# A change to a kernel

A Trainium2 kernel in Tile. Each change is traced through the code before it is run; then its result is given, and at the end why.

## The inputs

From the reference program:

~~~python
D_MODEL = 1024
BATCH = 1
SEQ = 512
DEPTH = 1
DEC_BATCH = 1
DEC_SEQ = 64
PAST_LEN = 256
CHUNK = 64
ML_HEADS = 4
ML_DHEAD = D_MODEL // ML_HEADS
ML_WIDTH = ML_HEADS * ML_DHEAD
CONV_W = 4
ATT_HEADS = 16
ATT_DHEAD = D_MODEL // ATT_HEADS
ATT_WIDTH = ATT_HEADS * ATT_DHEAD
BAND_CHUNKS = 8
MAX_REL = 128
D_FF = ((8 * D_MODEL) // 3 + 127) // 128 * 128
ALPHA = (2.0 * DEPTH) ** 0.25
BETA = (8.0 * DEPTH) ** -0.25
LN_EPS = 1e-5
NEG_INF = -1e30
SEG_SIZES = (ML_WIDTH,) * 4 + (ML_HEADS,) * 2 + (ATT_WIDTH,) * 3 + (D_MODEL,) * 2
SPLIT_IDX = [int(s) for s in np.cumsum(SEG_SIZES)[:-1]]
IN_WIDTH = int(sum(SEG_SIZES))
kernel_name = 'hybrid_streaming_mlstm_bandattn_step'
~~~

The reference program's inputs, by name, type and shape:

~~~text
x_prompt: float32 [1, 512, 1024]
x_sample: float32 [1, 64, 1024]
state_ml_conv: float32 [1, 1, 3, 2048]
state_ml_C: float32 [1, 1, 4, 256, 256]
state_ml_n: float32 [1, 1, 4, 256]
state_ml_m: float32 [1, 1, 4]
cache_att_k: float32 [1, 1, 256, 16, 64]
cache_att_v: float32 [1, 1, 256, 16, 64]
w_in: float32 [1, 1024, 9224]
b_ml_i: float32 [1, 4]
b_ml_f: float32 [1, 4]
ml_conv_w: float32 [1, 4, 2048]
ml_conv_b: float32 [1, 2048]
ml_norm_g: float32 [1, 1024]
att_rel_bias: float32 [1, 16, 257]
w_ml_proj: float32 [1, 1024, 1024]
w_att_proj: float32 [1, 1024, 1024]
w_out: float32 [1, 1024, 1024]
ffn1_w_gu: float32 [1, 1024, 5632]
ffn1_w_down: float32 [1, 2816, 1024]
ffn2_w_gu: float32 [1, 1024, 5632]
ffn2_w_down: float32 [1, 2816, 1024]
ln1_g: float32 [1, 1024]
ln1_b: float32 [1, 1024]
ln2_g: float32 [1, 1024]
ln2_b: float32 [1, 1024]
ln3_g: float32 [1, 1024]
ln3_b: float32 [1, 1024]
~~~

## The kernel

This version passes the check below. Parts that the changes do not touch are left out, as marked.

~~~python
import heapq
from collections import deque
from contextlib import ExitStack, nullcontext
import concourse.bass as bass
import concourse.tile as tile
from concourse import mybir
from concourse.masks import make_identity
from concourse._compat import with_exitstack
F32 = mybir.dt.float32
F32R = mybir.dt.float32r
I32 = mybir.dt.int32
AF = mybir.ActivationFunctionType
ALU = mybir.AluOpType
PSUM = bass.MemoryType.PSUM
P = 128
NP_ = 512
NS = 64
T = NP_ + NS
D = 1024
KT = D // P
FF = 2816
FT = FF // P
# ... lines 23 to 33 left out
C_HIST = 136
NCOL = 184
class Order:
# ... lines 37 to 43 left out
    def later(self, dt, fn):
        self.seq += 1
        heapq.heappush(self.heap, (self.now + dt, self.seq, fn))
    def pop(self):
        t, _, fn = heapq.heappop(self.heap)
# ... lines 49 to 70 left out
def tile_layer(ctx: ExitStack, tc: tile.TileContext, ins, outs):
    nc = tc.nc
    PE, ACT, DVE, POOL, SP = nc.tensor, nc.scalar, nc.vector, nc.gpsimd, nc.sync
    ctx.enter_context(tc.manual_schedule(engines={mybir.EngineType.PE}))
    od = Order()
    HALVES, BLOCKS = list(HALVES_[0]), list(BLOCKS_[0])
    later = od.later
    const = ctx.enter_context(tc.tile_pool(name="const", bufs=1))
    wpool = ctx.enter_context(tc.tile_pool(name="wpool", bufs=2))
    slots = ctx.enter_context(tc.tile_pool(name="slots", bufs=24))
    psum = ctx.enter_context(tc.tile_pool(name="psum", bufs=4, space=PSUM))
    dram = ctx.enter_context(tc.tile_pool(name="dram", bufs=1, space=bass.MemoryType.DRAM))
    uid = [0]
    def hot(off):
        def wrap(fn):
            def run(*a, **k):
                with tc.high_priority(offset=off):
                    return fn(*a, **k)
            return run
        return wrap
    def nm(s):
        uid[0] += 1
        return f"{s}_{uid[0]}"
    def slot(dt, pool=None, tag="s", **kw):
        return (pool or slots).tile([P, T], dt, tag=tag, name=nm(tag), **kw)
    def away(s):
        return dram.tile([P, T], F32, name=nm(s))
# ... lines 98 to 117 left out
    def tt(out, a, b, op, eng=None):
        return (eng or DVE).tensor_tensor(out, a, b, op=op)
    def stt(out, a, s, b, op0, op1):
        return DVE.scalar_tensor_tensor(out=out, in0=a, scalar=s, in1=b, op0=op0, op1=op1)
    def ts(out, a, s1, s2, op0, op1=None, eng=None):
        kw = {} if op1 is None else {"op1": op1}
        return (eng or DVE).tensor_scalar(out=out, in0=a, scalar1=s1, scalar2=s2, op0=op0, **kw)
    def pround(out, in_):
        return ts(out, in_, 1.0, 0.0, ALU.mult, ALU.add, eng=POOL)
    def blank(out, like, behind=None):
        with tc.issue_after(behind.ins) if behind is not None else nullcontext():
            ts(out, like, 0.0, 0.0, ALU.mult, ALU.add, eng=POOL)
# ... lines 130 to 139 left out
    FILL = ((), (), (), (60, 61, 62))
# ... lines 141 to 150 left out
    def add_lo(lo, hi, src):
        act(lo, f(hi), scale=-1.0)
        return POOL.dma_start(lo, src, accum_op=ALU.add)
    def early(pool, key, group):
        c = [k for k, _ in plan].index(key)
        raw = wpool.tile([P, 1024], F32, tag="wr", name=nm("wr"), bufs=2)
        SP.dma_start(raw, plan[c][1])
        hi, lo = parts[c] = tuple(pool.tile([P, 1024], F32R, tag=t, name=nm(t), bufs=len(group)) for t in ("eh", "el"))
# ... lines 159 to 161 left out
    def split_ds(c):
        what = plan[c][0][2]
        hi = wpool.tile([P, 1024], F32R, tag="wh", name=nm("wh"), bufs=NWB)
        lo = wpool.tile([P, 1024], F32R, tag="wl", name=nm("wl"), bufs=NWB)
# ... lines 166 to 174 left out
        elif what == "u":
            own = plan[c][0][0] == "dsap" and plan[c][0][1] > 0
            room = lambda: (slot(F32, opool[0], "o") if own else slot(F32))[:, :512]
            q = ds["q"] = [room() for _ in range(2)]
            ds["r"] = [room() for _ in range(2)] if own else [q[1]] * 2
# ... lines 180 to 249 left out
    def take(key):
        c = wst["taken"]
        assert plan[c][0] == key, (plan[c][0], key)
# ... lines 253 to 255 left out
        assert c in parts
        later(300, pump)
        return c
    def done(c):
        del parts[c]
        wst["used"] -= plan[c][0] not in EARLY + EARLY1
        later(50, pump)
    NORMAL = (((0,), (0,)), ((0,), (1,)))
# ... lines 264 to 276 left out
    def gemm(tiles, xs, cbs, passes=NORMAL, tags=None):
        ids = {}
        pss = {}
        last = {}
        for p, (tl, _) in enumerate(passes):
            for t in tl:
                last[t] = p
        for p, (tl, hl) in enumerate(passes):
            nch = len(tiles[tl[0]])
            k0 = 0
            for c in range(nch):
                for t in tl:
                    if (t, c) not in ids:
                        ids[t, c] = take(tiles[t][c][0])
                nk = tiles[tl[0]][c][1]
                for i in range(nk):
                    k = k0 + i
                    ww = slice(i * P, (i + 1) * P)
                    st, sp = k == 0, c == nch - 1 and i == nk - 1
                    for t in tl:
                        wh, wl = parts[ids[t, c]]
                        for hf in hl:
                            if (t, hf) not in pss:
                                pss[t, hf] = bank(tags[t] if tags else "mm")
                            xh, xl = xs.get(k, hf)
                            o = pss[t, hf][:, :HALVES[hf][1]]
                            mm(o, wh[:, ww], hs(xh, hf), st, False)
                            mm(o, wh[:, ww], hs(xl, hf), False, sp and wl is None)
                            if wl is not None:
                                mm(o, wl[:, ww], hs(xh, hf), False, sp)
                            od.tick()
                for t in tl:
                    if last[t] == p:
                        done(ids[t, c])
                k0 += nk
            for t in tl:
                for hf in hl:
                    cbs[t](hf, pss[t, hf][:, :HALVES[hf][1]])
# ... lines 315 to 336 left out
    def one(key):
        return [[(key, KT)]]
# ... lines 339 to 342 left out
    def plan_ffn(n):
        for j in range(CL[n]):
            for e in range(2):
                plan.append(((f"gu{n}", j, e), ins[f"w_gu{n}"][e * FT + j]))
        stops.append(len(plan))
        order = [(j, c) for c in range(3) for j in range(2)]
        for j in DS:
            order += [(j + 1, 0), (j + 1, 2)] + [(j, x) for x in "autb"] + [(j, 0), (j, 2)]
        order += [(j, c) for j in (*range(LAST[n], KT), *range(LAST[n], KT)) for c in range(3)]
        for j, c in order:
            if c in ("a", "u"):
                plan.append(((f"ds{n}", j, c), ins[f"w_dn{n}"][j + (c == "u")][:, KT * P:2 * KT * P]))
                continue
            if c in ("t", "b"):
                plan.append(((f"ds{n}", j, c), None))
                continue
            k0, nk = DC[c]
            plan.append(((f"dn{n}", j, c), ins[f"w_dn{n}"][j][:, k0 * P:(k0 + nk) * P]))
    def plan_in(cols_):
        for c in cols_:
            plan.append((("in", c), w_in[c]))
    plan_ffn(1)
    plan_in((48, 40, 32))
    plan.append(("if", ins["w_if"]))
    plan_in((59,))
    stops.append(len(plan))
    for j in range(1, KT):
        plan_in((*((49,) if j == 1 else ()), 40 + j, 32 + j))
    plan_in((*range(64, 70), 58))
    for j in range(0, KT, 2):
# ... lines 373 to 379 stand in the diff
    plan_ffn(2)
    stops.append(len(plan))
    wst["stop"] = stops[0]
    X = Act([(slot(F32R), slot(F32R)) for _ in range(KT)])
    first = ExitStack()
    fpool = first.enter_context(tc.tile_pool(name="first", bufs=1, side="right", reuse_waits="tile"))
    w0 = fpool.tile([P, 3, 1024], F32, name="w0")
    xr = [slot(F32) for _ in range(KT)]
    for c in range(3):
        parts[c] = tuple(wpool.tile([P, 1024], F32R, tag=t, name=nm(t), bufs=NWB) for t in ("wh", "wl"))
# ... lines 390 to 406 left out
    cols = const.tile([P, NCOL], F32, name="cols")
    SP.dma_start(cols, ins["cols"])
    one_ = const.tile([P, P], F32, name="one")
    POOL.memset(one_, 1.0)
# ... lines 411 to 414 left out
    POOL.memset(mhalf, -0.5)
    ones_d = const.tile([P, P], F32, name="ones_d")
    POOL.memset(ones_d, 1.0 / D)
    onec = const.tile([P, 1], F32, name="onec")
    POOL.memset(onec, 1.0 / D)
    def ccol(i):
        return cols[:, i:i + 1]
    idle = bank()
    for _ in range(WARM):
        PE.matmul(idle[:, 0:P], one_, one_, start=True, stop=True)
    def split_x(hf, k):
        hi, lo = X.p[k]
# ... lines 427 to 442 left out
    with tc.issue_after(prev.ins):
        act(ones_r, one_, scale=1.0 / P)
    first.close()
    def rsqrt_cols(pool, v, n, tag):
        y = pool.tile([P, n], F32, tag=tag, name=nm(tag))
        return y, POOL.tensor_tensor(y, v, mhalf[:, :n], op=ALU.pow)
    class Norm:
        def __init__(self, xs, scale, eps, gi, final=None, keep=False, away=None):
            self.away = away
            self.xs, self.scale, self.eps, self.gi, self.final, self.keep = xs, scale, eps, gi, final, keep
            self.stack = ExitStack()
            lp = self.lp = self.stack.enter_context(tc.tile_pool(name=nm("ln"), bufs=1, reuse_waits="tile"))
            self.c0, self.s1, self.s2 = slot(F32, lp, "c0"), slot(F32, lp, "s1"), slot(F32, lp, "s2")
# ... lines 456 to 460 left out
        def cb(self, j):
            return lambda hf, ps: self.collect(j, hf, ps)
        def half(self, j, hf):
            if j not in self.d:
                self.d[j] = slot(F32)
            return hs(self.d[j], hf)
        def fetch(self, j, eng):
            self.d[j] = slot(F32)
            eng.dma_start(self.d[j], self.away[j])
        def residual(self, j, hf):
# ... lines 471 to 473 left out
            if self.away is not None:
                stt(dh, dh, self.scale, hs(self.c0, hf), ALU.mult, ALU.subtract)
# ... lines 476 to 478 left out
            stt(dh, hs(f(xh), hf), self.scale, hs(self.c0, hf), ALU.mult, ALU.subtract)
            stt(dh, hs(f(xl), hf), self.scale, dh, ALU.mult, ALU.add)
            self.prepared.add((j, hf))
        def collect(self, j, hf, ps):
            dh = self.half(j, hf)
            if j == 0:
                if self.away is not None:
                    stt(dh, dh, self.scale, ps, ALU.mult, ALU.add)
                else:
                    xh, xl = self.xs.p[j]
                    stt(dh, hs(f(xh), hf), self.scale, ps, ALU.mult, ALU.add)
                    stt(dh, hs(f(xl), hf), self.scale, dh, ALU.mult, ALU.add)
                self.prepared.add((j, hf))
                later(2800, lambda: self.shift(hf, dh))
            else:
# ... lines 494 to 499 left out
                if j < KT - 1 and (self.away is None or j + 1 not in DS):
                    self.residual(j + 1, hf)
        def whole(self, j):
            d = self.d[j]
            stt(d, d, self.scale, self.c0, ALU.mult, ALU.subtract)
# ... lines 505 to 516 left out
        def shift(self, hf, dh):
            n = HALVES[hf][1]
            cp = bank()
            dr = self.lp.tile([P, 320], F32R, tag="dr", name=nm("dr"))[:, :n] if self.away is None else \
# ... lines 521 to 529 left out
            if self.away is not None and hf == 1:
                for j in range(2, LAST[1]):
                    later(600 if j < 4 else 12000, lambda j=j: self.whole(j))
        def moments(self, j, hf, dh):
# ... lines 534 to 541 left out
            if j == KT - 1 and self.away is not None:
                wst["behind"] = last
            if j == KT - 1:
                later(L_JOINT if hf and self.away is not None else L_STATS, lambda: self.stats(hf))
# ... lines 546 to 550 left out
        def stats(self, hf):
# ... lines 552 to 565 left out
            later(L_MEAN, lambda: self.centre(hf, bc, power))
            later(J_SPREAD if hf and self.away is not None else L_SPREAD, lambda: self.spread(hf, dg))
# ... lines 568 to 574 left out
        def rows(self):
            self.gb = [slot(F32)[:, :512] for _ in range(4)]
# ... lines 577 to 579 left out
        def turned(self, hf, dh, sq):
# ... lines 581 to 594 left out
            with tc.high_priority(offset=HOT):
                m = self.lp.tile([P, 3], F32, tag="m2", name=nm("m"), bufs=2)
                act(m[:, :nb], st[:, 0:nb])
                rs, _ = self.rsqrt(hf, st)
            z = {}
            for q in range(2):
                for b in range(nb):
                    z[b, q] = slot(F32)[:, :512]
# ... lines 603 to 607 left out
        def centre(self, hf, bc, power):
            mb = hs(self.c0, hf)
            act(mb, bc)
            with tc.issue_after(power.ins):
                for j in range(KT):
                    dh = hs(self.d[j], hf)
                    tt(dh, dh, mb, ALU.subtract, POOL if j in CP else DVE)
        def spread(self, hf, dg):
            rb = bank()[:, :HALVES[hf][1]]
            mm(rb, one_, dg, True, True)
            for j in range(KT):
                later(860 * j, lambda j=j: self.apply(j, hf, rb))
        def apply(self, j, hf, rb):
            if (j, 1) not in self.prepared:
                later(300, lambda: self.apply(j, hf, rb))
# ... lines 623 to 628 left out
            if self.final is None:
                if self.out.p[j] is None:
                    self.out.p[j] = (slot(F32R), slot(F32R))
                hi, lo = self.out.p[j]
                if self.keep:
                    act(dh, dh, AF.Identity, bias=b_)
                    if self.away is None:
# ... lines 636 to 652 left out
    class Combos:
# ... lines 654 to 656 left out
        def tile(self):
            self.n += 1
            return slot(F32R, self.pool, "tx", bufs=self.nx) if self.n <= self.nx else slot(F32R)
        @hot(70)
        def put(self, n, i, ka, kb, room, behind=None):
            t, hi, lo = self.sums[2 * i + n], room(), room()
# ... lines 663 to 739 left out
        def tile(self):
            return slot(F32R)
# ... lines 742 to 901 left out
    class Columns(Units):
        def __init__(self, pairs, sinks, out, pool, wp, combos):
            super().__init__([(w_in[a], w_in[b]) for a, b in pairs], 0, pool, wp, combos)
            self.sinks, self.out = sinks, out
        def outputs(self, u):
            u["o"] = [slot(F32, self.out, "st", bufs=8) for _ in range(2)]
            for e, o in enumerate(u["o"]):
                u[f"{e + 1}1"], u[f"{e + 1}2"] = o[:, :HT_], o[:, HT_:]
        def third(self, u):
            pass
        def done11(self, u):
            pass
        def done21(self, u):
            act(u["21"], u["X"], scale=-1.0)
        def done(self, u):
            self.sinks[u["j"]](u["o"])
# ... lines 918 to 967 left out
    XD = [away("xd") for _ in range(KT)]
    def ffn(xs, n, gi, raw, final=None, prev=None):
        hh = {}
        with tc.tile_pool(name=nm("hr"), bufs=FT, side="right", reuse_waits="tile") as hr, \
                tc.tile_pool(name=nm("h0"), bufs=2 * NH0, side="right", reuse_waits="tile") as h0, ExitStack() as wstack:
            lastact = []
            def gate_cb(j):
                def cb(hf, ps):
# ... lines 976 to 979 left out
            def up_cb(j):
                def cb(hf, ps):
# ... lines 982 to 988 left out
            un = GateUp(n, j0, hr, None, None, combos)
            def weights():
                un.wp = wstack.enter_context(tc.tile_pool(name=nm("sw"), bufs=1, side="right", reuse_waits="tile"))
# ... lines 992 to 1011 left out
            with wstack, tc.tile_pool(name=nm("st"), bufs=1, side="right", reuse_waits="tile") as un.tp, \
                    tc.tile_pool(name=nm("sx"), bufs=1, side="right", reuse_waits="tile") as sx:
# ... lines 1014 to 1038 left out
                def tail():
# ... lines 1040 to 1046 left out
            with tc.tile_pool(name=nm("h1"), bufs=n1, side="right", reuse_waits="tile") as h1, \
                    tc.tile_pool(name=nm("hc"), bufs=n2, side="right", reuse_waits="tile") as hc:
                hp_.pools[1:3] = (h1, "hb", n1), (hc, "hc", n2)
                hp_.upto(7)
                ln = Norm(xs, 2.0 * ALPHA, 4.0 * EPS, gi, final, keep=final is None,
                          away=[ins["xT"][:, k] for k in range(KT)] if prev is None else XD)
# ... lines 1053 to 1070 left out
                for j, hl in [(j, (hf,)) for hf in (0, 1) for j in range(LAST[n], KT)]:
                    gemm([[((f"dn{n}", j, c), nk) for c, (_, nk) in enumerate(DC)]], hp_, [ln.cb(j)], (((0,), hl),))
        return ln
    ln1 = ffn(X, 1, 0, xr)
    H = ln1.out
    gstack = ExitStack()
    gp = gstack.enter_context(tc.tile_pool(name="gate", bufs=1, side="right", reuse_waits="tile"))
# ... lines 1078 to 1082 left out
    tp = tstack.enter_context(tc.tile_pool(name="gtmp", bufs=1, side="right", reuse_waits="tile"))
# ... lines 1084 to 1090 left out
    POOL.memset(z4, 0.0)
    POOL.memset(rows, 0.0)
    POOL.memset(mw, 0.0)
# ... lines 1094 to 1097 left out
    POOL.memset(tcol[:, 4, :], 1.0)
    gdone = []
    vf0, kf0, qf0 = (slot(F32, tp, t) for t in ("vf0", "kf0", "qf0"))
# ... lines 1101 to 1105 left out
    def gate_rows():
        with tc.issue_after(un.first.ins):
            yield stt(t1, fx, -1.0, fx, ALU.mult, ALU.max)
        yield act(t1, t1, AF.Exp, scale=-1.0)
        yield ts(t2, t1, 2.0, None, ALU.add)
        for a in range(0, T, 144):
            yield DVE.reciprocal(t2[:, a:a + 144], t2[:, a:a + 144])
# ... lines 1113 to 1121 left out
        for a, b in ((0, NP_), (NP_, T)):
            yield DVE.tensor_tensor_scan(out=bcum[:, a:b], data0=z4.to_broadcast([4, b - a]), data1=t3[:, a:b], initial=0.0,
                                         op0=ALU.add, op1=ALU.add)
        yield tt(arow, li, bcum, ALU.subtract)
        yield DVE.tensor_tensor_scan(out=mrow[:, :NP_], data0=z4.to_broadcast([4, NP_]), data1=arow[:, :NP_], initial=0.0,
                                     op0=ALU.add, op1=ALU.max)
        yield DVE.tensor_tensor_scan(out=mrow[:, NP_:], data0=z4.to_broadcast([4, NS]), data1=arow[:, NP_:],
                                     initial=scol[:, 2:3], op0=ALU.add, op1=ALU.max)
        yield tt(mt, bcum, mrow, ALU.add)
        SP.dma_start(outs["m"][:, 0:1], mt[:, NP_ - 1:NP_])
        SP.dma_start(outs["m"][:, 1:2], mt[:, T - 1:T])
        for i, (a, b) in enumerate(((0, NP_), (NP_, T))):
# ... lines 1134 to 1136 left out
        yield act(rows[64:68, :], mt, AF.Exp, scale=-1.0)
        yield act(wd[:, 0:64], mrow[:, NP_:], AF.Exp, bias=scol[:, 2:3], scale=-1.0)
        yield act(wd[:, 64:65], mrow[:, T - 1:T], AF.Exp, bias=scol[:, 2:3], scale=-1.0)
# ... lines 1140 to 1142 left out
        for b in range(5):
# ... lines 1144 to 1146 left out
            yield DVE.tensor_copy(tcol[:w, b, :].rearrange("p (g h) -> p g h", h=4),
                                  ps[:w, :96].rearrange("p (g r) -> p g r", r=32)[:, :, 0:4])
        gdone.append(1)
# ... lines 1150 to 1156 left out
    def out_cb(t, key, j):
        def cb(hf, ps):
# ... lines 1159 to 1162 left out
        return cb
    def att_qkv(j):
        ap_ = apool[0]
        st = {}
        def bias():
# ... lines 1168 to 1171 left out
            def mask():
                for e in range(2):
                    POOL.memset(G[0:64, e, 448:512], NEG)
            later(4000, mask)
        vc = vcs[j % 2]
        if j == 0:
            st["G"], vp, kp = G0, vp0, kp0
            with tc.issue_after(combos.last.ins):
                for e in range(2):
                    POOL.memset(G0[e][0:64, 448:512], NEG)
# ... lines 1182 to 1187 left out
        def v_past():
            for b in range(2):
                with tc.issue_after(added["in", 42].ins) if j < 2 else nullcontext():
                    pround(vc[:, 5 + b, :, 0:64], vp4[:, b])
                tt(vc[:, 5 + b, :, 64:128], vp4[:, b], f(vc[:, 5 + b, :, 0:64]), ALU.subtract, POOL)
        later(11500 if j < 2 else 6200, lambda: once_free(v_past))
        vf = vf0 if j == 0 else slot(F32)
        def v_tr():
            for b0, nb in ((0, 4), (4, 1)):
                w = P if b0 < 4 else NS
                ps = bank()
                for b in range(nb):
                    a = (b0 + b) * P
                    transpose(ps[:w, b * P:(b + 1) * P], vf[:, a:a + w], ident)
# ... lines 1202 to 1207 left out
        if j == 1:
            gemm(one(("in", 49)), H, [out_cb(vf, "v", 1)])
        elif j:
            SP.dma_start(vf, VA[j])
        def once_free(fn):
            if valued[0] < 3 * (j - 1):
                later(300, lambda: once_free(fn))
            else:
                fn()
        later(2240 if j else 12500, lambda: once_free(v_tr))
# ... lines 1218 to 1220 left out
        kf = kf0 if j == 0 else slot(F32)
        new = {}
        def dup(src, c0, n, e):
# ... lines 1224 to 1227 left out
            if n == T:
# ... lines 1229 to 1231 left out
                else:
                    POOL.dma_start(h_[o, cc], h_[r, cc])
                tt(l_[r, cc], src[r], f(h_[r, cc]), ALU.subtract)
                if j == 0:
                    DVE.tensor_copy(l_[o, cc], f(l_[r, cc]))
                else:
                    POOL.dma_start(l_[o, cc], l_[r, cc])
            else:
                with tc.issue_after(new[1].ins):
                    pround(h_[r, cc], src[r])
                    pround(h_[o, cc], src[r])
                    tt(l_[r, cc], src[r], f(h_[r, cc]), ALU.subtract, POOL)
                    pround(l_[o, cc], f(l_[r, cc]))
        if j > 0:
            gemm(one(("in", 40 + j)), H, [out_cb(kf, "k", j)])
        if j:
            bias()
        for e in range(2):
            if j:
                later(640 + 5240 * e, lambda e=e: dup(kf, 0, T, e))
            later(6000 + 500 * e, lambda e=e: dup(kp, T, NPAST, e))
        qs = ap_.tile([P, 2, T], F32R, tag="qs", name=nm("qs"))
        st["q"] = qs
        def q_cb(hf, ps):
            for e in range(2):
                r = slice(64 * e, 64 * e + 64)
                act(hs(qs[0:64, e, :], hf), ps[r], scale=0.125)
                stt(hs(qs[64:128, e, :], hf), ps[r], 0.125, hs(f(qs[0:64, e, :]), hf), ALU.mult, ALU.subtract)
        if j > 0:
            gemm(one(("in", 32 + j)), H, [q_cb])
# ... lines 1262 to 1268 left out
    def att_core(j, st):
        ap_ = apool[0]
        vc, (kh, kl), qs, G = st["v"], st["k"], st["q"], st["G"]
        o_ = slot(F32, opool[0], "o")
        OT.append(o_)
        PT = {}
        def softmax(sc, mx, w, then):
# ... lines 1276 to 1278 left out
            def scale():
                DVE.reciprocal(mx[:, 3:4], mx[:, 2:3])
                ts(sc[:, :w], sc[:, :w], mx[:, 3:4], None, ALU.mult)
                later(3000, then)
            later(3000, scale)
        @hot(20)
        def ttr(out, ps, g, acc):
            DVE.tensor_tensor_reduce(out=out, in0=ps, in1=g, op0=ALU.add, op1=ALU.max, scale=1.0, scalar=-3e38,
                                     accum_out=acc)
        def tiles():
            return (ap_.tile([P, 512], F32, tag="sc", name=nm("sc"), bufs=6),
                    ap_.tile([P, 4], F32, tag="mx", name=nm("mx"), bufs=6))
        def score(e, i):
# ... lines 1292 to 1296 left out
            sc, mx = tiles()
            ttr(sc[:, :w], ps[:, :w], G[e][:, 512 - w:512], mx[:, 0:1])
            softmax(sc, mx, w, lambda: turn(e, i, sc))
        def turn(e, i, sc):
# ... lines 1301 to 1310 left out
            if i == 3:
                later(2720, lambda: values(e))
        @hot(0)
        def values(e):
# ... lines 1315 to 1322 left out
            tt(o_[64 * e:64 * e + 64, :NP_], po[0:64, :], tmp, ALU.add)
        def score_s():
            sc, mx = tiles()
            for e in range(2):
                ps = bank()
                q = qs[:, e, NP_:T]
                for s0, n, kk in ((0, NPAST, T), (NPAST, NS, NP_)):
# ... lines 1330 to 1333 left out
            POOL.memset(sc[:, 320:384], 0.0)
            softmax(sc, mx, 320, lambda: turn_s(sc))
        def turn_s(sc):
# ... lines 1337 to 1344 left out
            later(4320, lambda: values_s(th, tl))
        def values_s(th, tl):
# ... lines 1347 to 1352 left out
            for e in range(2):
                act(o_[64 * e:64 * e + 64, NP_:T], po[0:64, 64 * e:64 * e + 64])
        t = 4500 if j else 7000
        for e in range(2):
            for i in range(4):
                later(t, lambda e=e, i=i: score(e, i))
                t += (900, 1100, 1500, 1800)[i]
            if e == 0:
                later(t, score_s)
# ... lines 1362 to 1364 left out
    def q0_cb(hf, ps):
        q0.append(ACT.activation(hs(qf0, hf), ps, AF.Copy))
    pstack = ExitStack()
    stp = pstack.enter_context(tc.tile_pool(name="st", bufs=1, side="right", reuse_waits="tile"))
    e1 = pstack.enter_context(tc.tile_pool(name="early1", bufs=1, side="right", reuse_waits="tile"))
    cw = pstack.enter_context(tc.tile_pool(name="cw", bufs=1, side="right", reuse_waits="tile"))
    combos = Combos(H, ln1.d, [slot(F32, stp, "st", bufs=8) for _ in range(8)], NX_IN)
    GD = {c: away("gd") for c in (0, 1, 2, 3, 6, 7)}
    VD, OD = [away("vd") for _ in range(KT)], [away("od") for _ in range(KT)]
    def keep_v(c, tiles):
        for e in range(2):
            SP.dma_start(VD[c + e], tiles[e])
    def keep_o(c, tiles):
        for e in range(2):
            last = act(tiles[e], tiles[e], AF.Sigmoid)
            SP.dma_start(OD[c + e], tiles[e])
        if c == 0:
            with tc.issue_after(last.ins):
                act(g59, g59, AF.Sigmoid)
            SP.dma_start(GD[3], g59)
    def keep_g(c, tiles):
# ... lines 1386 to 1399 stand in the diff
    un.load(1)
    later(12500, lambda: un.lead(0, e1))
    g59 = slot(F32, e1, "g")
    def g59_cb(hf, ps):
        act(hs(g59, hf), ps)
    gemm([[(("in", 48), KT)], [(("in", 40), KT)], [(("in", 32), KT)], [("if", KT)]], H,
         [out_cb(vf0, "v", 0), out_cb(kf0, "k", 0), q0_cb, gate_cb], WAVE_M)
    gemm(one(("in", 59)), H, [g59_cb])
    for i in range(4):
        combos.last = combos.add(i)
    ln1.close()
    past0 = slot(F32)
    vp0, kp0 = past0[:, 0:NPAST].rearrange("p (b c) -> p b c", c=P), past0[:, NPAST:2 * NPAST]
    G0 = [slot(F32)[:, 0:512] for _ in range(2)]
# ... lines 1414 to 1417 left out
    with tc.tile_pool(name="cx", bufs=1, side="right", reuse_waits="tile") as cx:
        combos.pool = cx
        un.pool = un.tp = cx
        free = [5]
        def room():
            free[0] -= 1
            return slot(F32R) if free[0] >= 0 else combos.tile()
        for i in range(4):
            combos.put(1, i, "t2", "t4", room)
        with tc.issue_after(combos.last.ins):
            un.prep(0, "s")
        un.prep(0, "t")
        for i in range(4):
            combos.put(0, i, "t1", "t3", room, un.lo)
        combos.rest()
        un.first = combos.lo
        un.load(2)
        def tail():
# ... lines 1436 to 1439 left out
        od.bg.append((GR, gate_rows()))
        un.run(tail)
    pstack.close()
    opool.append(ostack.enter_context(tc.tile_pool(name="op", bufs=8, reuse_waits="tile")))
    apool[0] = astack.enter_context(tc.tile_pool(name="att", bufs=1, reuse_waits="tile"))
    vcs = [apool[0].tile([P, 7, 2, P], F32R, name=nm("vc")) for _ in range(2)]
    for vc in vcs:
        for e in range(2):
            later(11500, lambda vc=vc, e=e: blank(vc[NS:P, 4, e, :], one_[NS:P, :], added["in", 42]))
    for j in range(KT):
        st = att_qkv(j)
# ... lines 1451 to 1454 left out
    for j in range(KT):
        s = slot(F32) if j < 4 else slot(F32, gap, "ga")
        sg.append(s)
# ... lines 1458 to 1460 left out
        gemm(one(("in", 64 + j)), H, [lambda hf, ps, j=j: keep_cb(hf, ps, j)])
        if j == 3:
# ... lines 1463 to 1466 left out
            ospool = tc.tile_pool(name="os", bufs=32, reuse_waits="tile")
            osp = ostack.enter_context(ospool)
            gap = ostack.enter_context(tc.tile_pool(name="ga", bufs=4, reuse_waits="tile"))
            OS = Act()
            osq = []
            def os_split():
                OS.p[:] = [None] * KT
                for j in (0, 4, 1, 5, 2, 6, 3, 7):
                    o_ = OT[j]
                    hi, lo = slot(F32R, osp, "os"), slot(F32R, osp, "os")
# ... lines 1477 to 1480 left out
                osq.append(1)
                a, b = slice(0, HT_), slice(HT_, T)
                for i in range(4):
# ... lines 1484 to 1486 left out
                    d.update(b11=(h1[:, a], l1[:, a]), b21=(h2[:, a], l2[:, a]), b22=(h2[:, b], l2[:, b]))
# ... lines 1488 to 1492 left out
                for i in range(KT):
                    r, (ka, kb) = (OT[i], ("t4", "t2")) if i < 4 else (OT[i], ("t1", "t3"))
                    hi, lo = slot(F32R, osp, "os"), slot(F32R, osp, "os")
# ... lines 1496 to 1504 left out
            OB = [{} for _ in range(4)]
            od.bg.append((1000, os_split()))
    g58 = slot(F32)
# ... lines 1508 to 1511 left out
    gemm(one(("in", 58)), H, [g58_cb])
    od.force(lambda: osq)
    MD = [away("md") for _ in range(KT)]
    def ap_pair(j):
# ... lines 1516 to 1518 left out
        o1, o2 = slot(F32, opool[0], "o"), slot(F32, opool[0], "o")
        def step(n):
            if n in (1, 3, 4):
                with tc.high_priority(offset=100):
                    act(*{1: (o1[:, A], X), 3: (o1[:, B], X), 4: (o2[:, B], Z)}[n], scale=-1.0 if n == 4 else 1.0)
# ... lines 1524 to 1533 left out
                with tc.high_priority(offset=60):
                    stt(g2[:, A], X, -1.0, g2[:, A], ALU.mult, ALU.mult)
                    SP.dma_start(MD[j + 1], g2)
        seven("dsap", j, OB, X, Y, Z, step)
    od.force(lambda: not OT)
    for j in range(0, KT, 2):
        ap_pair(j)
    sg.clear()
    ostack.close()
    sgp = gstack.enter_context(tc.tile_pool(name="sg0", bufs=4, side="right", reuse_waits="tile"))
    hstack = ExitStack()
# ... lines 1545 to 1550 stand in the diff
    kwh, kwl = (mp.tile([P, 5, 256], F32R, name=s) for s in ("kwh", "kwl"))
    W4 = [mp.tile([P, NS], F32R, name=nm("W4")) for _ in range(2)]
    hf_ = mp.tile([P, 5, 258], F32, name="hf")
    POOL.memset(hf_[NS:P, 4, :], 0.0)
    for t in (*(x[NS:P, 4, a:a + P] for x in (kwh, kwl, vh, vl) for a in (0, P)), *(x[NS:P, :] for x in W4)):
        blank(t, one_[NS:P, :t.free_size()])
    zero = mp.tile([P, 10], F32, name="zero")
    POOL.memset(zero, 0.0)
    DVE.tensor_copy(vh[:, :, 256:257], one_[:, 0:5].unsqueeze(2))
    DVE.tensor_copy(vh[:, :, 257:258], zero[:, 0:5].unsqueeze(2))
    DVE.tensor_copy(vl[:, :, 256:258], zero.rearrange("p (a b) -> p a b", b=2))
    LR = 3 + NP_ + 3 + NS
# ... lines 1563 to 1568 stand in the diff
                DVE.tensor_copy(R[:, 515:518], cols[:, C_HIST + 3 * ct:C_HIST + 3 * ct + 3])
                with tc.high_priority(offset=120):
                    act(R[:, 3:259], ps)
            else:
                with tc.high_priority(offset=120):
                    act(R[:, 259:515], ps[:, :256])
                    act(R[:, 518:582], ps[:, 256:320])
# ... lines 1576 to 1582 stand in the diff
            stt(U, R[:, w:w + LU], ccol(C_CW + 4 * ct + w), U, ALU.mult, ALU.add)
        q = slot(F32, mp, "qf", bufs=2)
        hi, lo = room(), room()
        with tc.issue_after(order["exp"].ins) if "exp" in order else nullcontext():
            for a, b, u in ((0, NP_, 0), (NP_, T, NP_ + 3)):
                order["silu"] = act(q[:, a:b], U[:, u:u + b - a], AF.Silu)
        @hot(300)
        def fin():
            act(hi, q, scale=scale)
            later(1040, lambda: stt(lo, q, scale, f(hi), ALU.mult, ALU.subtract))
            if tail is not None:
                POOL.tensor_copy(tail, q[:, NP_:])
        later(2800, fin)
        return q, hi, lo
    def turn5(src, sink):
        for b0, nb in ((0, 4), (4, 1)):
            w = P if b0 < 4 else NS
            ps = bank()
            for b in range(nb):
                a = (b0 + b) * P
                transpose(ps[:w, b * P:(b + 1) * P], src[:, a:a + w], ident)
            with tc.high_priority(offset=100):
                sink(b0, nb, w, ps[:w, :nb * P].rearrange("p (b c) -> p b c", c=P))
    hid, states, backs, order = [0], [0], [0], {}
    def ml_kq(h):
        st = {"k": [], "q": [], "og": [slot(F32, hp, "og") for _ in range(2)]}
        for e in range(2):
            ct = 8 + 2 * h + e
            cb = conv_start(ct)
            gemm(one(("in", ct)), H, [cb])
            kf, hi, lo = conv_rest(ct, 1.0 / 16, lambda: slot(F32R))
            st["k"].append((hi, lo))
            ce = slice(e * P, (e + 1) * P)
            def k_sink(b0, nb, w, v4, ce=ce):
                assert states[0] == 2 * h
                for b in range(nb):
                    ws = tcol[:w, b0 + b, 4 + h:5 + h]
                    act(kwh[:w, b0 + b, ce], v4[:, b, :], scale=ws)
                    stt(kwl[:w, b0 + b, ce], v4[:, b, :], ws, f(kwh[:w, b0 + b, ce]), ALU.mult, ALU.subtract)
            later(10600 if h or not e else 11800, lambda kf=kf, s=k_sink: turn5(kf, s))
        for e in range(2):
            vf = slot(F32, mp, "vf", bufs=2)
            SP.dma_start(vf, VD[2 * h + e])
            SP.dma_start(st["og"][e], OD[2 * h + e])
            ce = slice(e * P, (e + 1) * P)
            def v_sink(b0, nb, w, v4, ce=ce):
                act(vh[:w, b0:b0 + nb, ce], v4)
                tt(vl[:w, b0:b0 + nb, ce], v4, f(vh[:w, b0:b0 + nb, ce]), ALU.subtract)
            def v_turn(vf, sink):
                if hid[0] < 5 * h:
                    later(300, lambda: v_turn(vf, sink))
                else:
                    turn5(vf, sink)
# ... lines 1636 to 1647 stand in the diff
        mb, mb2 = bank(), bank()
        pick = sel[:, h:h + 1].to_broadcast([P, P])
        mm(mb, pick, mr[:, :NP_], True, True)
        mm(mb2[:, 0:130], pick, mr[:, NP_:], True, True)
        Mb = mp.tile([P, T], F32, tag="Mb", name=nm("Mb"))
        wdb = mp.tile([P, 66], F32, tag="wdb", name=nm("wdb"))
        with tc.high_priority(offset=120):
            act(Mb[:, :NP_], mb)
            act(Mb[:, NP_:], mb2[:, 0:64])
            act(wdb, mb2[:, 64:130])
        st["wdb"] = wdb
        c0 = mp.tile([P, 516], F32, tag="c0", name=nm("c0"))
        c0v = c0.rearrange("p (e c) -> p e c", c=258)
        SP.dma_start(c0v, ins["C0"][h])
        ch = mp.tile([P, 2, 258], F32R, tag="ch", name=nm("ch"))
        cl = mp.tile([P, 2, 258], F32R, tag="cl", name=nm("cl"))
        st["C"] = (c0v, ch, cl)
        D = st["D"] = {}
        def decays():
            for b in (4, 0, 1, 2, 3):
                s0 = b * P
                n, w = (NP_ - s0, P) if b < 4 else (NS, NS)
                d = D[b] = mp.tile([P, n], F32, tag=f"D{b}", name=nm("D"))
                with tc.issue_after(order["silu"].ins):
                    order["exp"] = act(d[:w, :], Mb[:w, s0:s0 + n], AF.Exp, scale=-1.0, bias=tcol[:w, b, h:h + 1])
                POOL.affine_select(out=d[:w, 0:w], in_=d[:w, 0:w], pattern=[[1, w]], compare_op=ALU.is_ge, fill=0.0,
                                   base=0, channel_multiplier=-1)
            with tc.issue_after(order["exp"].ins):
                act(ch, c0v)
            tt(cl, c0v, f(ch), ALU.subtract)
        later(6000, decays)
    def ml_early(h, st):
        st["W"] = W = []
        wdb, D = st["wdb"], st["D"]
        qs_ = mp.tile([P, 2, 2, NS], F32R, tag="qsc", name=nm("qsc"))
        qt = st["qtail"]
# ... lines 1684 to 1688 left out
        later(7000, carry)
        st["qs"] = qs_
        def weights(b):
            s0 = b * P
            n, w = (NP_ - s0, P) if b < 4 else (NS, NS)
# ... lines 1694 to 1699 left out
            if b < 4:
                Wh, Wl = (mp.tile([P, n], F32R, tag=f"W{x}{b}", name=nm("W")) for x in "hl")
                W.append((Wh, Wl))
            else:
                assert hid[0] >= 5 * h
                Wh, Wl = W4
            tt(d[:w, :n], ps[:w, :n], d[:w, :n], ALU.mult)
            act(Wh[:w, :n], d[:w, :n])
            tt(Wl[:w, :n], d[:w, :n], f(Wh[:w, :n]), ALU.subtract)
        for b in range(5):
            later(10000 + 2100 * b if h == 3 else 11000 + 2600 * b, lambda b=b: weights(b))
    def ml_late(h, st):
        W, (c0, ch, cl), wdb, qs_ = st["W"], st["C"], st["wdb"], st["qs"]
        mv = mp.tile([P, 5, 2], F32, tag="mv", name=nm("mv"))
        dn = mp.tile([P, 5, 2], F32, tag="dn", name=nm("dn"))
        def state(e):
            ce = slice(e * P, (e + 1) * P)
            ps = bank()
            for s in range(4):
                mm3(ps[:, :258], kwh[:, s, ce], kwl[:, s, ce], vh[:, s, :], vl[:, s, :], s == 0, s == 3)
            cn = mp.tile([P, 258], F32, tag="cn", name=nm("cn"), bufs=2)
            with tc.high_priority(offset=100):
                act(cn, ps[:, :258])
            SP.dma_start(outs["pC"][h, :, e, :], cn)
            ps = bank()
            mm3(ps[:, :258], kwh[:, 4, ce], kwl[:, 4, ce], vh[:, 4, :], vl[:, 4, :], True, True)
            cn = mp.tile([P, 258], F32, tag="cs", name=nm("cs"), bufs=2)
            with tc.high_priority(offset=100):
                stt(cn, c0[:, e, :], wdb[:, 64:65], ps[:, :258], ALU.mult, ALU.add)
            SP.dma_start(outs["sC"][h, :, e, :], cn)
            states[0] += 1
        def hidden(b):
            assert backs[0] == 2 * h
            ps = bank()
            if b < 4:
                w = P
                terms = [(W[s][0][:, (b - s) * P:(b - s + 1) * P], W[s][1][:, (b - s) * P:(b - s + 1) * P],
                          vh[:, s, :], vl[:, s, :]) for s in range(b + 1)]
            else:
                w = NS
                terms = [(W4[0], W4[1], vh[:, 4, :], vl[:, 4, :])]
                terms += [(qs_[:, 0, e, :], qs_[:, 1, e, :], ch[:, e, :], cl[:, e, :]) for e in range(2)]
            for i, (a, al, v, vl_) in enumerate(terms):
                mm3(ps[:w, :258], a, al, v, vl_, i == 0, i == len(terms) - 1)
            with tc.high_priority(offset=60):
                act(hf_[:w, b, :], ps[:w, :258])
            bst = mp.tile([P, 6], F32, tag="bst", name=nm("bst"), bufs=2)
            DVE.bn_stats(bst[:w, :], hf_[:w, b, 0:256])
            DVE.bn_aggr(mv[:w, b, :], bst[:w, :])
            hid[0] += 1
        @hot(100)
        def norm():
# ... lines 1752 to 1755 left out
            DVE.reciprocal(r, v)
            tt(v, r, r, ALU.mult)
            tt(v, v, mv[:, :, 1], ALU.mult)
            var = mp.tile([P, 5], F32, tag="var", name=nm("var"))
            ts(var, v, EPS, None, ALU.add)
            rs, _ = rsqrt_cols(mp, var, 5, "mrs")
# ... lines 1762 to 1765 left out
            for e in range(2):
                later(5200 + 2600 * e if h == 3 else 7200 + 3400 * e, lambda e=e: back(e))
        def back(e):
            pt, pt2 = bank(), bank()
            backs[0] += 1
            for b in range(5):
                o = pt[:, b * P:(b + 1) * P] if b < 4 else pt2[:, :P]
                transpose(o, hf_[:, b, e * P:(e + 1) * P], ident)
            og, g = st["og"][e], ccol(C_NG + 2 * h + e)
            with tc.high_priority(offset=100):
                stt(og[:, :NP_], pt, g, og[:, :NP_], ALU.mult, ALU.mult)
                stt(og[:, NP_:], pt2[:, :NS], g, og[:, NP_:], ALU.mult, ALU.mult)
            HF.append(og)
        def start():
            POOL.memset(mv, 0.0)
        later(0, start)
        for e in range(2):
            later(5500 + 1800 * e, lambda e=e: state(e))
        for b in range(5):
            later(16000 + 1800 * b if h == 3 else 19500 + 2200 * b, lambda b=b: hidden(b))
        later(25500 if h == 3 else 31000, norm)
    mg = Act()
    sg = {}
    def gate(j, pool, tag, func=AF.Copy):
        s = sg[j] = slot(F32, pool, tag)
        gemm(one(("in", 56 + j)), H, [lambda hf, ps, s=s: act(hs(s, hf), ps, func)])
    od.space = 380
    for h in range(4):
        st = ml_kq(h)
        ml_early(h, st)
        ml_late(h, st)
        for c in FILL[h]:
# ... lines 1798 to 1801 left out
    SP.dma_start(outs["conv"], conv_st)
    mstack.close()
    rstack = ExitStack()
    mgp = rstack.enter_context(tc.tile_pool(name="mg", bufs=16, side="right", reuse_waits="tile"))
    hts = ExitStack()
    htp = hts.enter_context(tc.tile_pool(name="ht", bufs=16, side="right", reuse_waits="tile"))
    gmp = hts.enter_context(tc.tile_pool(name="gm", bufs=4, reuse_waits="tile"))
    HT = Act()
    def ht_split():
        for o in HF:
            hi, lo = slot(F32R, htp, "H"), slot(F32R, htp, "H")
            act(hi, o)
            yield tt(lo, o, f(hi), ALU.subtract)
            HT.p.append((hi, lo))
        for c in raw:
            yield act(sg[c], sg[c], AF.Sigmoid)
            gated.append(c)
        yield None
    gated = [0, 1, 2, 3, 7]
    raw = [c - 56 for cs in FILL for c in cs]
    od.bg.append((1300, ht_split()))
    matt = [slot(F32) if j < 4 else slot(F32, gmp, "gm") for j in range(KT)]
    for m, d in zip(matt, MD):
        SP.dma_start(m, d)
    for j in range(4):
        sg[j] = slot(F32, sgp, "sg")
# ... lines 1828 to 1830 left out
    def mp_cb(j):
        def cb(hf, ps):
# ... lines 1833 to 1835 left out
            tt(m, m, s, ALU.add, POOL)
            if len(mg.p) <= j:
                mg.p.append((slot(F32R, mgp, "mg"), slot(F32R, mgp, "mg")))
# ... lines 1839 to 1841 left out
        return cb
    for j in range(KT):
        gemm(one(("mp", j)), HT, [mp_cb(j)])
# ... lines 1845 to 1847 left out
    ln2 = Norm(H, ALPHA, EPS, 1, keep=True)
    estack = ExitStack()
    epool = estack.enter_context(tc.tile_pool(name="early", bufs=1, reuse_waits="tile"))
    for i, key in enumerate(EARLY):
        later(4000 + 6800 * i, lambda key=key: early(epool, key, EARLY))
    for j in range(5):
        gemm(one(("o", j)), mg, [ln2.cb(j)])
    gemm([[(("o", j), KT)] for j in (5, 6, 7)], mg, [ln2.cb(j) for j in (5, 6, 7)], SKEW3, ["mm", "mm", "aux"])
# ... lines 1856 to 1861 left out
def kernel(**inputs):
# ... lines 1863 to 1876 left out
    cols = np.zeros((P, NCOL), np.float32)
    for i in range(3):
        cols[:, C_LN + 16 * i:C_LN + 16 * i + 8] = colvec(a[f"ln{i + 1}_g"][0])
        cols[:, C_LN + 16 * i + 8:C_LN + 16 * i + 16] = colvec(a[f"ln{i + 1}_b"][0])
    cols[:, C_CW:C_CW + 64] = a["ml_conv_w"][0].reshape(4, 16, P).transpose(2, 1, 0).reshape(P, 64)
    cols[:, C_CB:C_CB + 16] = colvec(a["ml_conv_b"][0])
    cols[:, C_NG:C_NG + 8] = colvec(a["ml_norm_g"][0])
    cols[:, C_HIST:C_HIST + 48] = a["state_ml_conv"][0, 0].reshape(3, 16, P).transpose(2, 1, 0).reshape(P, 48)
# ... lines 1885 to 1893 left out
    arrays = {
        "xT": np.ascontiguousarray(x.T.reshape(KT, P, T).transpose(1, 0, 2)),
        "cols": cols,
# ... lines 1897 to 1922 left out
    o = {k: np.asarray(r[f"out_{k}"]) for k, _ in _OUTS}
# ... lines 1924 to 1929 left out
    for c in (o["pC"], o["sC"]):
        c = c.transpose(0, 2, 1, 3).reshape(4, 256, 258)
        res.append((c[None, None, :, :, :256], c[None, None, :, :, 256]))
    m = o["m"]
    out = (y[None, :NP_], y[None, NP_:], conv[None, None, 0], conv[None, None, 1],
           res[0][0], res[1][0], res[0][1], res[1][1], m[None, None, :, 0], m[None, None, :, 1],
           kk[:NP_].reshape(1, 1, NP_, 16, 64), kk[NP_:].reshape(1, 1, NS, 16, 64),
           vv[:NP_].reshape(1, 1, NP_, 16, 64), vv[NP_:].reshape(1, 1, NS, 16, 64))
    return tuple(np.ascontiguousarray(z) for z in out)
~~~

## The check

Each version is built for the chip and then run in the instruction-level simulator with its race detector on. The run must end, and the outputs must be finite and agree with the reference within bounds. A version can fail by a data race, a semaphore race, a deadlock, NaN or inf, wrong values, a read of memory that it has not written, or a refusal by the build. The simulator fills memory that was never written with NaN and refuses most reads of bytes that still belong to an earlier tile. Tile gives a tile its slot at its first write; tiles of one tag take their slots in the order in which the code first writes them, while other ready work may be reordered; a deadlock over slots is found when the kernel is built. The race detector takes semaphore waits and drains, with what follows from them, as order. Queue order serves between TensorE's matmuls and transposes, except in the row-tile case below; on another engine it does not order a compute instruction's write after an earlier compute instruction's read, whatever the distance. It also counts as data races, when nothing orders them, two engines on one PSUM bank and 32-partition quadrant, reads included; two matmuls from different row tiles of one tiling mode into one bank and quadrant; and two Pool instructions in which different Q7 cores both read or both write the same 16 partitions, the cores being counted from each operand's start partition. A wait on an engine's compute instruction covers its earlier compute instructions. Most reads of SBUF or PSUM bytes last written under another tensor's name are refused, padding included.

## Change 1, to the kernel above

~~~diff
--- before.py
+++ after.py
@@ -373,7 +373,7 @@
         a, b = ins["w_ap"][j], ins["w_ap"][j + 1]
         plan += [(("dsap", j, x), w) for x, w in (("a", a), ("u", b), ("t", None), ("b", b[:, :512]))]
     for h in range(4):
-        plan_in((8 + 2 * h, 9 + 2 * h, 2 * h, 2 * h + 1, *FILL[h]))
+        plan_in((8 + 2 * h, 9 + 2 * h, 2 * h, *FILL[h]))
     plan_in((63,))
     plan += [(("mp", j), ins["w_mp"][j]) for j in range(KT)]
     plan += [(("o", j), ins["w_o"][j]) for j in range(KT)]
@@ -1386,14 +1386,18 @@
         for e in range(2):
             act(tiles[e], tiles[e], AF.Sigmoid)
             SP.dma_start(GD[c + e], tiles[e])
+    QD = {c: away("qd") for c in (1, 3, 5, 7)}
+    def keep_q(c, tiles):
+        for e in range(2):
+            SP.dma_start(QD[c + 2 * e], tiles[e])
     VA = {c: away("va") for c in range(2, KT)}
     def keep_a(c, tiles):
         for e in range(2):
             SP.dma_start(VA[c + e], tiles[e])
             SP.dma_start(outs["v"][:, c + e, :], tiles[e])
-    KEEP = {48: keep_a, 16: keep_v, 24: keep_o, 56: keep_g, 64: keep_g}
-    pairs = [(c, b) for c in range(0, KT, 2) for b in (16, 24)] + [(0, 56), (6, 64), (2, 48), (4, 48), (6, 48)]
-    un = Columns([(b + c, b + c + 1) for c, b in pairs],
+    KEEP = {0: keep_q, 48: keep_a, 16: keep_v, 24: keep_o, 56: keep_g, 64: keep_g}
+    pairs = [(c, b) for c in range(0, KT, 2) for b in (16, 24)] + [(0, 56), (6, 64), (2, 48), (4, 48), (6, 48), (1, 0), (5, 0)]
+    un = Columns([(b + c, b + c + (1 if b else 2)) for c, b in pairs],
                  [lambda tiles, c=c, fn=KEEP[b]: fn(c, tiles) for c, b in pairs],
                  stp, None, cw, combos)
     un.load(0)
@@ -1545,6 +1549,7 @@
     hp = hstack.enter_context(tc.tile_pool(name="hp", bufs=8, reuse_waits="tile"))
     HF = []
     mstack = ExitStack()
+    rqp = mstack.enter_context(tc.tile_pool(name="rq", bufs=1, side="right", reuse_waits="tile"))
     mp = mstack.enter_context(tc.tile_pool(name="ml", bufs=1, reuse_waits="tile"))
     conv_st = mp.tile([P, 16, 6], F32, name="conv_st")
     vh, vl = (mp.tile([P, 5, 258], F32R, name=s) for s in ("vh", "vl"))
@@ -1563,6 +1568,8 @@
     LU = LR - 3
     R = mp.tile([P, LR], F32, name="R")
     POOL.memset(R[:, 0:3], 0.0)
+    RQ = rqp.tile([P, LR], F32, name="RQ")
+    POOL.memset(RQ[:, 0:3], 0.0)
     def conv_start(ct):
         def cb(hf, ps):
             if hf == 0:
@@ -1576,7 +1583,13 @@
                 POOL.tensor_copy(conv_st[:, ct, 0:3], R[:, 512:515])
                 POOL.tensor_copy(conv_st[:, ct, 3:6], R[:, 579:582])
         return cb
-    def conv_rest(ct, scale, room, tail=None):
+    def conv_load(ct):
+        DVE.tensor_copy(RQ[:, 515:518], cols[:, C_HIST + 3 * ct:C_HIST + 3 * ct + 3])
+        SP.dma_start(RQ[:, 3:515], QD[ct][:, 0:NP_])
+        SP.dma_start(RQ[:, 518:582], QD[ct][:, NP_:])
+        POOL.tensor_copy(conv_st[:, ct, 0:3], RQ[:, 512:515])
+        POOL.tensor_copy(conv_st[:, ct, 3:6], RQ[:, 579:582])
+    def conv_rest(ct, scale, room, tail=None, R=R):
         U = mp.tile([P, LU], F32, tag="U", name=nm("U"))
         ts(U, R[:, 0:LU], ccol(C_CW + 4 * ct), ccol(C_CB + ct), ALU.mult, ALU.add)
         for w in range(1, 4):
@@ -1636,12 +1649,13 @@
             later(7500 + 6500 * e, lambda vf=vf, s=v_sink, fn=v_turn: fn(vf, s))
         ml_decay(h, st)
         qtail = mp.tile([P, 2, NS], F32, tag="qtail", name=nm("qtail"))
-        for e in range(2):
-            ct = 2 * h + e
-            cb = conv_start(ct)
-            gemm(one(("in", ct)), H, [cb])
-            _, hi, lo = conv_rest(ct, 1.0, lambda: slot(F32R, mp, "qk", bufs=4), qtail[:, e, :])
-            st["q"].append((hi, lo))
+        room = lambda: slot(F32R, mp, "qk", bufs=4)
+        conv_load(2 * h + 1)
+        later(1000, lambda: st.update(q1=conv_rest(2 * h + 1, 1.0, room, qtail[:, 1, :], RQ)[1:]))
+        cb = conv_start(2 * h)
+        gemm(one(("in", 2 * h)), H, [cb])
+        _, hi, lo = conv_rest(2 * h, 1.0, room, qtail[:, 0, :])
+        st["q"] = [(hi, lo), st["q1"]]
         st["qtail"] = qtail
         return st
     def ml_decay(h, st):
~~~

### Trace

**1. The hunks, in order.**
- `plan_in` per head drops column `2*h+1`.
- `QD` holds four DRAM tiles. `keep_q` stores into them, `KEEP` gains key 0, and `pairs` gains `(1,0)` and `(5,0)`, with column step 2 when `b` is 0.
- A new right-side pool `rq` is opened on `mstack`.
- `RQ` is `[P, LR]` fp32, with its first three columns zeroed.
- `conv_load` fills `RQ` and `conv_st`. `conv_rest` takes `R` as an argument.
- `ml_kq` runs one q gemm instead of two. The odd column's convolution is put behind `later(1000, ...)`.

**2. Plan against takes.** The plan for h=0 is now 8, 9, 0; for h=1, 10, 11, 2; for h=3, 14, 15, 6 and then FILL 60, 61, 62. `ml_kq` takes 8+2h, 9+2h, 2h. The `assert plan[c][0] == key` in `take` holds for all four heads.

**3. Pairs and sinks.** `(1,0)` gives columns (1, 3), and `keep_q(1)` writes QD[1] and QD[3]. `(5,0)` gives (5, 7), written to QD[5] and QD[7]. Where b is nonzero the second column is still `b + c + 1`. All four `QD` keys are written before head 0 reads QD[1], and they are DRAM tiles made by `away`, as `VD` is. The bodies of `Units.run` and `load` are left out.

**4. RQ contents.** LR = 3+512+3+64 = 582. The memset covers 0:3, the DVE copy 515:518, and the DMAs 3:515 and 518:582, so every column is written. `conv_st` takes 512:515 (samples 509 to 511) and 579:582 (the last three). The operands are SBUF and DRAM, legal for Pool, DVE and SP. Reloading RQ for the next head over the previous `conv_rest` reads is a tracked write after read on one tile. RQ adds about 2.3 KiB, and no total can be formed from the printed lines.

**5. Is `st["q1"]` present when read?** The gemm for column 2h issues 8 k-tiles × (256+320) columns × 3 matmuls = 13824 columns, about 5760 ns at 2.4 GHz. `od.tick()` runs 16 times. A callback due at 1000 falls early in that span. `Order.tick` is left out, but with due times in ns the key exists. In `qk` (bufs=4) the q1 pair is written by `fin` near 3800 and by the callback it queues, near 4840, before the q0 pair is even asked for, and one head uses exactly four. The list keeps e=0 first, as does `qtail`.

**6. What went away with the second q gemm?** Its PE time, about 5760 ns, also separated the v and k callbacks from `ml_late`. Call V0 the moment `conv_rest` for k e=1 has returned in head 0. Due times from V0:
- k turn e=1: `later(10600 if h or not e else 11800, ...)` gives V0+11800.
- v turns: `later(7500 + 6500 * e, ...)` gives V0+7500 and V0+14000.
- `ml_late` starts after `ml_decay` and the q gemms. `state(e)` is due 5500 + 1800e after that.

Before the change, `state(0)` was due at V0 + 11520 + 5500 = 17020 plus other PE work, which is after 14000. Now it is V0 + 5760 + 5500 = 11260 plus other work, here called x.

**7. How large is x in head 0?** Between V0 and `ml_late`, the printed PE work is:
- `ml_decay`'s two matmuls, 512 + 130 = 642 columns;
- the k e=0 `turn5`, due at K0+10600, which is about V0+4840: five 128-column transposes.

At one cycle per column these take about 530 ns. If fp32 is charged at four cycles per column they take about 2140 ns. The Trainium skill does not give a fp32 column rate, and the clock that `Order` keeps is unseen. No earlier head exists, so no `weights` or `hidden` falls into this span. For `state(0)` to come after the second v turn, x must exceed 2740. Both estimates fall short: `state(0)` is due between about 11800 and 13400, against 14000.

**8. Does anything hold `state` back?** `state` has no guard:
`mm3(ps[:, :258], kwh[:, s, ce], kwl[:, s, ce], vh[:, s, :], vl[:, s, :], ...)`. It reads all 258 columns of `vh`, so both v halves. The heap is served by due time, so it is emitted ahead of `v_turn` for e=1. Tile derives dependencies from accesses already traced, and a write traced later gives this read nothing to wait for. PE is in `manual_schedule`, so its order is the written one.

**9. What those bytes hold in head 0.** `vh` and `vl` are `mp` tiles with these earlier writes: columns 256:258, the blanking of partitions NS:P in block 4, and `v_sink` e=0 into 0:128. Columns 128:256 of blocks 0 to 3 have no writer until `v_sink` e=1. `state(0)` would read them unwritten, which is NaN in the simulator. The slot is already owned, since the constant columns were written first.

**10. The k assertion.** `assert states[0] == 2 * h` in `k_sink` e=1 is due at 11800. If x is under about 540, `state(0)` has already run, states[0] is 1, and tracing stops with an AssertionError. With fp32 charged at its heavier cost, the assertion passes and step 9 stands.

**11. Later heads.** For h ≥ 1, `v_turn` waits for `hid >= 5h`, while earlier `weights` and `hidden` work stretches the span. There an early `state` would use the previous head's v, giving finite wrong values. Head 0 comes first. The `backs[0] == 2 * h` assertion in `hidden` needs a spacing of about 22100 between heads; three gemms give 17300 plus other PE work, and the sum is not settled by printed lines.

**12. Weighing.** Data placement, plan and shapes hold. The fault forecast is that `state(0)` of head 0 is emitted before the second half of v is written, so unwritten SBUF is read. The rival is the assertion at build if the clock charges little for the extra work. A pass would need more than 2.7 µs of unseen PE work inside head 0's span.

Verdict before the run: it reads memory that it has not written, or goes out of bounds (chance of passing: 19 in 100).

### Result

The version read memory that it had not written, or went out of bounds.

~~~text
RuntimeError: Attempt to read data for sbuf tensor vh_11025 (id: 1276) accessed memory that's potentially conflicting with
  - os_1583_10224 (line 95, id: 1173)
~~~

## Trying a fix

Step 9 found it. `vh_11025` is the `vh` that `state(0)` reads before `v_sink` e=1; bytes in its unwritten half still belong to `os_1583_10224`, an `osp` tile, and the read is refused. A repair must hold `state` until both v halves of its own head are traced.

~~~diff
--- before.py
+++ after.py
@@ -1618,4 +1618,5 @@
                 sink(b0, nb, w, ps[:w, :nb * P].rearrange("p (b c) -> p b c", c=P))
     hid, states, backs, order = [0], [0], [0], {}
+    vturns = [0]
     def ml_kq(h):
         st = {"k": [], "q": [], "og": [slot(F32, hp, "og") for _ in range(2)]}
@@ -1647,4 +1648,5 @@
                 else:
                     turn5(vf, sink)
+                    vturns[0] += 1
             later(7500 + 6500 * e, lambda vf=vf, s=v_sink, fn=v_turn: fn(vf, s))
         ml_decay(h, st)
@@ -1728,4 +1730,7 @@
         dn = mp.tile([P, 5, 2], F32, tag="dn", name=nm("dn"))
         def state(e):
+            if vturns[0] < 2 * h + 2:
+                later(300, lambda: state(e))
+                return
             ce = slice(e * P, (e + 1) * P)
             ps = bank()
~~~

`vturns` reaches 2h+2 only after both `turn5` calls of head h, so `state` follows both v writes; the k turns fall due earlier still. In head 0 the delay is about 1 to 3 µs. The risks are the shorter heads: the `backs` assertion in `hidden`, `weights` against `hid`, and a stale v read by `hidden` if turns slip far. Other PE work probably leaves room, though the clock is unseen. Chance of passing: 73 in 100.

The patched version passed the check.

The run confirms that holding `state` behind `vturns` cures the read; the patched version was not run on a chip. It gives up only `state`'s fixed due time and keeps the one q gemm. The forecast's "about 1 to 3 µs" is off: step 7's due times, 11800 to 13400 against 14000, give 0.6 to 2.2 µs, plus at most one 300 ns re-queue. `hidden` reads `vh` too and still relies on spacing.

## Why change 1 failed

The check's rule decides: most reads of bytes that still belong to an earlier tile are refused, this matmul's read of `vh` among them, even where the reading tile already owns its slot through other columns. Before the change only the second q gemm's time kept `state(0)` behind the second v turn, 17020 against 14000; no guard did. On a chip PE would multiply leftover `os` data into `pC` and `sC`: harm, not run.

The trace in hindsight. The forecast was right. Steps 6 to 8 decided it.

Step 9's "which is NaN in the simulator" is false: the bytes still belonged to an `os` tile, and the read was refused.

Step 11's "spacing of about 22100 between heads" holds only up to head 2. For head 3 `hidden` is due at 16000, so 41600 − 16000 = 25600 is needed.

Step 12's "more than 2.7 µs of unseen PE work" is too much: x includes the printed work, estimated in step 7 at 530 to 2140 ns, so between about 600 and 2210 ns of unseen work would have put `state(0)` after the second v turn.

Step 7 guesses the unseen clock, and step 5 rests on it too. The result settles that `state(0)` was emitted before the second v turn, so x stayed under 2740 if the gemm is charged as in step 5, and that the `k_sink` assertion did not stop the build. The patched version keeps that assertion, and it also passes the `backs` assertion that step 11 left open.

To carry over. When a change removes a gemm from a kernel whose callbacks are placed by time offsets, recompute each consumer's due time against its producer's, and look for a guard wherever the consumer reads what another callback writes, above all a buffer filled in parts.
